# A change to a kernel

A Trainium2 kernel in Tile. Each change is traced through the code before it is run; then its result is given, and at the end why.

## The inputs

From the reference program:

~~~python
D_MODEL = 1024
BATCH = 1
SEQ = 1024
DEPTH = 2
CTX_LEN = 256
GRID_W = 64
D_RWKV = D_MODEL // 2
RWKV_HEAD = 64
N_RWKV_HEADS = D_RWKV // RWKV_HEAD
LORA_W = 64
LORA_A = 64
LORA_G = 128
N_DIR = 2
RWKV_COLS = 3 * D_RWKV + N_DIR * LORA_W + N_DIR * LORA_A + LORA_G
N_MLA_HEADS = 8
QK_NOPE = 64
QK_ROPE = 32
QK_DIM = QK_NOPE + QK_ROPE
V_HEAD = 64
Q_LORA = 384
KV_LORA = 256
MLA_COLS = Q_LORA + KV_LORA + QK_ROPE
IN_COLS = RWKV_COLS + MLA_COLS
D_MIX = D_RWKV + N_MLA_HEADS * V_HEAD
D_FF = 2816
CONV_W = 3
Q_BLOCK = 128
ROPE_BASE = 10000.0
DEEPNORM_ALPHA = (2 * DEPTH) ** 0.25
DEEPNORM_BETA = (8 * DEPTH) ** -0.25
LN_EPS = 1e-5
RMS_EPS = 1e-6
GN_EPS = 64e-5
kernel_name = "hymba_rwkv7_mla_convffn_deepnorm_dit"
F32 = jnp.float32
~~~

The reference program's inputs, by name, type and shape:

~~~text
x: float32 [1, 1024, 1024]
c: float32 [1, 1024]
ctx: float32 [1, 256, 1024]
c_ctx: float32 [1024]
w_ada: float32 [2, 1024, 6144]
b_ada: float32 [2, 6144]
w_in: float32 [2, 1024, 2592]
rwkv_conv: float32 [2, 3, 1920]
w0: float32 [2, 2, 512]
w_b: float32 [2, 2, 64, 512]
a0: float32 [2, 2, 512]
a_b: float32 [2, 2, 64, 512]
g_b: float32 [2, 128, 512]
k_k: float32 [2, 512]
k_a: float32 [2, 512]
r_k: float32 [2, 8, 64]
gn_g: float32 [2, 512]
gn_b: float32 [2, 512]
q_norm_g: float32 [2, 384]
w_uq: float32 [2, 384, 768]
kv_norm_g: float32 [2, 256]
w_ukv: float32 [2, 256, 1024]
w_o: float32 [2, 1024, 1024]
ln1_g: float32 [2, 1024]
ln1_b: float32 [2, 1024]
w_up: float32 [2, 1024, 5632]
ffn_conv_w: float32 [2, 3, 5632]
ffn_conv_b: float32 [2, 5632]
w_down: float32 [2, 2816, 1024]
ln2_g: float32 [2, 1024]
ln2_b: float32 [2, 1024]
~~~

## The kernel

This version passes the check below. Parts that the changes do not touch are left out, as marked.

~~~python
import math
from contextlib import ExitStack
import concourse.bass as bass
import concourse.tile as tile
from concourse import mybir
F32 = mybir.dt.float32
F32R = mybir.dt.float32r
AF = mybir.ActivationFunctionType
ALU = mybir.AluOpType
AX = mybir.AxisListType
PSUM = bass.MemoryType.PSUM
DRAM = bass.MemoryType.DRAM
DEPTH = 2
NLAT = 1024
NCTX = 256
NTOK = NLAT + NCTX
D = 1024
KT = 8
H = 8
NP = 4
# ... lines 21 to 23 left out
RMS_EPS = 1e-6
GN_EPS = 64e-5
QK_SCALE = 96 ** -0.5
C0 = math.exp(-0.5)
SEGS = [(0, 512), (512, 512), (1024, 256)]
CUTS = [(0,), (1,), (2,)]
PV_CONV = 0
PV_W0 = 45
PV_A0 = 53
PV_KK = 61
PV_KA = 65
PV_RK = 69
PV_GNG = 73
PV_GNB = 77
PV_QN = 81
PV_KVN = 84
# ... lines 40 to 42 left out
PV_BA = 294
PV_N = 342
# ... lines 45 to 47 left out
CO_LE = 320
CO_REV = 384
CO_I32 = 448
CO_SEL = 480
CO_ONE = 482
# ... lines 53 to 59 stand in the diff
    return ap.to_broadcast(shape)
def segs_of(need_ctx):
    return SEGS if need_ctx else SEGS[:2]
class Kern:
    def __init__(self, tc, a, out, dbg=None):
# ... lines 65 to 68 left out
    def run(self):
        tc, nc, a = self.tc, self.nc, self.a
        with ExitStack() as st:
            dp = st.enter_context(tc.tile_pool(name="dram", bufs=1, space=DRAM))
            cp = st.enter_context(tc.tile_pool(name="const", bufs=1, reuse_waits="tile"))
            self.cst = cp.tile([128, CO_N], F32, name="cst")
            nc.sync.dma_start(out=self.cst, in_=a["consts"])
            self.ident = self.cst[:, CO_ID:CO_ID + 128]
            self.mhalf = cp.tile([128, 16], F32, name="mhalf")
            nc.vector.memset(self.mhalf, -0.5)
            self.mods = [dp.tile([2, 6, D], F32, name=f"mods{l}") for l in range(DEPTH)]
            self.xres = [dp.tile([NTOK, D], F32, name=f"xres{i}") for i in range(3)]
            self.bkD = [dp.tile([2, 2, NP, 128, NTOK], F32, name=f"bkD{l}") for l in range(DEPTH)]
            self.kkD = [dp.tile([2, 2, NP, 128, NTOK], F32, name=f"kkD{l}") for l in range(DEPTH)]
            self.vtD = [dp.tile([2, NTOK // 128, 128, NP, 128], F32, name=f"vtD{l}") for l in range(DEPTH)]
# ... lines 84 to 88 left out
            self.gD = [dp.tile([NP, 128, NTOK], F32, name=f"gD{l}") for l in range(DEPTH)]
            self.boD = [dp.tile([NP, 128, NTOK], F32, name=f"boD{l}") for l in range(DEPTH)]
# ... lines 91 to 98 left out
            with tc.tile_pool(name="uT0", bufs=1, reuse_waits="tile") as up:
# ... lines 100 to 104 left out
            with tc.tile_pool(name="uT1", bufs=1, reuse_waits="tile") as up:
# ... lines 106 to 111 left out
            with tc.tile_pool(name="uT2", bufs=1, reuse_waits="tile") as up:
# ... lines 113 to 118 left out
    def mod_setup(self, st, bufs, pp):
        tc, nc, a = self.tc, self.nc, self.a
        M = self.M = Ctx()
        M.p = st.enter_context(tc.tile_pool(name="mod", bufs=bufs, reuse_waits="tile"))
        M.pp = pp
        cc = M.p.tile([128, 8, 2], F32, name="cc", bufs=1)
        nc.sync.dma_start(out=cc, in_=a["cc"])
        M.sc = M.p.tile([128, 8, 32], F32, name="sc", bufs=1)
        nc.gpsimd.memset(M.sc, 0.0)
        nc.scalar.activation(M.sc[:, :, 0:2], cc, AF.Silu)
    def mod_tile(self):
        return self.M.p.tile([128, 4, 256], F32, name="wt", tag="wt", bufs=5)
# ... lines 131 to 164 stand in the diff
    def fold(self, l, which, lp, n):
        nc = self.nc
        g, b = [bc(self.pv[lp][:, None, PV_LN + 8 * j:PV_LN + 8 * j + 8], [128, 2, 8]) for j in (2 * n, 2 * n + 1)]
        sh, sc = self.msc[l][:, which], self.msc[l][:, which + 1]
        t = self.msc[l][:, 4]
        nc.vector.tensor_tensor(t, sc, b, op=ALU.mult)
        nc.vector.tensor_tensor(sh, sh, t, op=ALU.add)
        nc.vector.tensor_tensor(sc, sc, g, op=ALU.mult)
    def make_u(self, y, t, l, which, p, pp, eng, uf_bufs=2, dve=False, halves=(0, 1)):
# ... lines 174 to 176 left out
        for hf in halves:
# ... lines 178 to 183 left out
            for j in range(4):
                k = 4 * hf + j
                sh, sc = [self.msc[l][:, which + m, r, k:k + 1] for m in range(2)]
# ... lines 187 to 192 left out
    def first_u(self, p, pp, pj):
        nc, a = self.nc, self.a
        def tile(name, n):
            return p.tile([128, NTOK], F32, name=name, tag="t", bufs=9)[:, :n]
        def load(t):
            x = tile("xt", D)
            nc.sync.dma_start(out=x, in_=self.residual(0, t))
            return x
        k4 = lambda t: t[:, :1024].rearrange("p (k n) -> p k n", k=4)
        spare = [lambda tag=f"{nm}{i}": k4(p.tile([128, NTOK], F32R, name="wt", tag=tag).bitcast(F32))
                 for i in range(3) for nm in ("lh", "ll")]
# ... lines 204 to 210 stand in the diff
                    self.make_u(xt[t], t, 0, 0, p, pp, nc.gpsimd, 2, True, (0,))
        for t in range(10):
            self.make_u(xt[t] if t < 4 else load(t), t, 0, 0, p, pp, nc.gpsimd, 2, True, (1,) if t < 4 else (0, 1))
    def split_w(self, src, n, p):
        nc = self.nc
# ... lines 216 to 222 stand in the diff
            lo = p.tile([128, 512], F32R, name="wlo", tag="wlo")
            nc.vector.tensor_tensor(lo[:, :m], raw[:, :m], hi[:, :m], op=ALU.subtract)
            w.append((hi, lo))
        return w
# ... lines 227 to 238 stand in the diff
        w = [pv[:, wcol + j:wcol + j + 1] for j in range(3)]
        nc.scalar.activation(o[:, f:t], ps[:, f:t], AF.Identity, scale=w[1], bias=0.0 if bias is None else bias)
        for b, e in ((0, NLAT), (NLAT, NTOK)):
            b1, e1 = max(f, b + 1), min(t, e)
            if b1 < e1:
                nc.vector.scalar_tensor_tensor(o[:, b1:e1], ps[:, b1 - 1:e1 - 1], w[0], o[:, b1:e1], op0=ALU.mult, op1=ALU.add)
            b1, e1 = max(f, b), min(t, e - 1)
            if b1 < e1:
                nc.vector.scalar_tensor_tensor(o[:, b1:e1], ps[:, b1 + 1:e1 + 1], w[2], o[:, b1:e1], op0=ALU.mult, op1=ALU.add)
    def in_proj(self, l, up):
# ... lines 249 to 279 stand in the diff
                        h = p.tile([128, NTOK], F32R, name="lh", tag=f"lh{i}")
                        lo = p.tile([128, NTOK], F32R, name="ll", tag=f"ll{i}")
                        nc.scalar.activation(h[:, :n], ps[:, :n], AF.Copy, scale=g)
# ... lines 283 to 298 stand in the diff
                    for t in range(n // 128):
                        nc.tensor.matmul(ps[:, t * 128:(t + 1) * 128], bc(rs[:, t:t + 1], [128, 128]), self.ident,
                                         start=True, stop=True)
                    rb = tmp("rb")
                    nc.scalar.activation(rb[:, :n], ps[:, :n], AF.Copy, scale=scale)
                    return rb
                def times(ps, rb, n):
# ... lines 306 to 316 stand in the diff
                nc.gpsimd.tensor_tensor(kr[:, :NLAT], kr[:, :NLAT], kx[:, :NLAT], op=ALU.add)
                nc.sync.dma_start(out=self.krD[l], in_=kr)
# ... lines 319 to 329 stand in the diff
                    n = 0
                    for k in range(2):
                        for c_, w_ in ((ch, 0), (ch, 1), (cl, 0)):
                            nc.tensor.matmul(ps, c_[k][s][:, o:o + 128], w[k][w_], start=n == 0, stop=n == 5)
                            n += 1
# ... lines 335 to 391 stand in the diff
            nc.gpsimd.memset(rst[:, 0::64], 0.0)
            wb = p.tile([128, 512], F32, name="wb", tag="wb")
            nc.sync.dma_start(out=wb, in_=a["w_b"][l])
            ab = p.tile([128, 512], F32, name="ab", tag="ab")
            nc.sync.dma_start(out=ab, in_=a["a_b"][l])
            hb = p.tile([128, 16], F32, name="hb", tag="hb")
            nc.vector.tensor_scalar(hb, pv[:, PV_W0:PV_W0 + 16], 0.5, None, op0=ALU.mult)
# ... lines 399 to 516 stand in the diff
        self.wo = [None] * 8
        for k in range(N_EARLY - 1, -1, -1):
            self.wo[k] = [wp.tile([128, D], F32R, name=f"{nm}{k}") for nm in ("lo", "hi")][::-1]
        with self.tc.tile_pool(name=f"or{l}", bufs=2, side="right", reuse_waits="tile") as p:
            for k in range(N_EARLY):
                self.split_wo(l, k, p, "raw")
    def split_wo(self, l, k, p, tag):
        nc = self.nc
        hi, lo = self.wo[k]
        for o in (0, 512):
            cols = slice(o, o + 512)
            raw = p.tile([128, 512], F32, name="raw", tag=tag)
# ... lines 529 to 531 left out
    def mixer(self, l, wst):
        tc = self.tc
        with ExitStack() as st:
            R = self.R = Ctx()
            R.pp = st.enter_context(tc.tile_pool(name=f"Rp{l}", bufs=2, space=PSUM, reuse_waits="tile"))
            R.pq = st.enter_context(tc.tile_pool(name=f"Rq{l}", bufs=1, space=PSUM, reuse_waits="tile"))
            self.attn_setup(l, st)
            self.rwkv_setup(l, st)
            need_ctx = l < DEPTH - 1
# ... lines 541 to 563 left out
    def rwkv_setup(self, l, st):
        tc, nc = self.tc, self.nc
        R = self.R
        R.p = st.enter_context(tc.tile_pool(name=f"R{l}", bufs=1, reuse_waits="tile"))
        R.sr = ExitStack()
        R.pr = R.sr.enter_context(tc.tile_pool(name=f"Q{l}", bufs=1, side="right", reuse_waits="tile"))
        R.eps = R.p.tile([128, 1], F32, name="eps")
        nc.gpsimd.memset(R.eps, GN_EPS)
        R.st = {}
# ... lines 573 to 582 left out
        nc, R, p, pp, pv = self.nc, self.R, self.R.p, self.R.pp, self.pv[l]
# ... lines 584 to 590 left out
        sq = tile("sq", "kb")
# ... lines 592 to 594 left out
        nc.scalar.activation(sq, var, AF.Ln, bias=R.eps, scale=1.0 / 64)
        nc.scalar.activation(sq, sq, AF.Exp, scale=-0.5)
        nc.gpsimd.tensor_tensor(y, y, bc(pv[:, None, PV_GNG:PV_GNG + 4, None], [128, 2, NP, 64]), op=ALU.mult)
        nc.vector.tensor_tensor(y, y, sq, op=ALU.mult)
# ... lines 599 to 603 left out
    def rwkv_prep(self, l, i):
        nc = self.nc
        R = self.R
        p, pp, cst = R.pr, R.pp, self.cst
        need_ctx = l < DEPTH - 1
        AB = p.tile([128, 16, 64], F32, name="AB", tag="AB", bufs=2)
        half = [slice(0, 64), slice(64, 128)]
# ... lines 611 to 661 left out
    def rwkv_inv(self, l, i, AB):
        nc = self.nc
        R = self.R
        p, pp, cst = R.pr, R.pp, self.cst
# ... lines 666 to 680 left out
            tmp = p.tile([128, 152], F32, name="tmp", tag="tmp")
# ... lines 682 to 694 left out
        pp, cst = R.pp, self.cst
        AB, TD = R.inv
        X = R.X[i % 2]
        ps = R.pq.tile([128, 16, 32], F32, name="p1", tag="q")
# ... lines 699 to 704 left out
        ps = R.pq.tile([128, 16, 32], F32, name="p2", tag="q")
# ... lines 706 to 714 left out
        p, pp = R.p, R.pq
        X = R.X[i % 2]
        half = [slice(0, 64), slice(64, 128)]
# ... lines 718 to 727 left out
        ps = psum()
# ... lines 729 to 733 left out
        ps = psum()
# ... lines 735 to 779 left out
    def attn_setup(self, l, st):
# ... lines 781 to 783 left out
        A.p = st.enter_context(tc.tile_pool(name=f"A{l}", bufs=1, reuse_waits="tile"))
        A.ps = st.enter_context(tc.tile_pool(name=f"As{l}", bufs=1, space=PSUM, reuse_waits="tile"))
        A.pp = st.enter_context(tc.tile_pool(name=f"Ap{l}", bufs=1, space=PSUM, reuse_waits="tile"))
# ... lines 787 to 793 left out
                raw = p.tile([128, NTOK], F32, name="raw", tag="P", bufs=3)[0:96]
                nc.sync.dma_start(out=raw[0:64], in_=self.kD[l][2 * h + e])
                nc.sync.dma_start(out=raw[64:96], in_=self.krD[l])
                k = p.tile([96, 2, NTOK], F32R, name="ka", tag=f"ka{e}")
# ... lines 798 to 802 left out
        raw = p.tile([96, 2, 128], F32, name="qr", tag="qr", bufs=2)
# ... lines 804 to 808 left out
        k0 = key_segs[0][0]
        nk = NTOK - k0
# ... lines 811 to 847 left out
        half = [slice(0, 64), slice(64, 128)]
# ... lines 849 to 888 left out
        stt = p.tile([128, 2, 6], F32, name="bn", tag="bn", bufs=2)
# ... lines 890 to 903 left out
    def out_proj(self, l, up, wst):
        tc, nc, a = self.tc, self.nc, self.a
        need_ctx = l < DEPTH - 1
        self.alloc_u(up)
        with ExitStack() as st:
            p = st.enter_context(tc.tile_pool(name=f"op{l}", bufs=2, reuse_waits="tile"))
            pp = st.enter_context(tc.tile_pool(name=f"opp{l}", bufs=2, space=PSUM, side="right", reuse_waits="tile"))
            wp = wst.enter_context(tc.tile_pool(name=f"ox{l}", bufs=1, side="right", reuse_waits="tile"))
# ... lines 912 to 921 left out
                self.wo[k] = [wp.tile([128, D], F32R, name=f"{nm}{k}") for nm in ("lo", "hi")][::-1]
# ... lines 923 to 944 left out
                    ps = pp.tile([128, 512], F32, name="ps", tag="ps")
# ... lines 946 to 957 left out
    def ffn(self, l, up):
        tc, nc, a = self.tc, self.nc, self.a
        last = l == DEPTH - 1
        nt = 8 if last else 10
        segs = (0, 1) if last else (0, 1, 2)
        n = nt * 128
        pv = self.pv[l]
        ng = FF_T // 2
        with ExitStack() as st:
            ap = st.enter_context(tc.tile_pool(name=f"fa{l}", bufs=1, reuse_waits="tile"))
            acc = [ap.tile([128, D], F32, name=f"acc{t}") for t in range(nt)]
            fp = st.enter_context(tc.tile_pool(name=f"ff{l}", bufs=1, reuse_waits="tile"))
            pd = st.enter_context(tc.tile_pool(name=f"ffd{l}", bufs=2, space=PSUM, side="right", reuse_waits="tile"))
# ... lines 971 to 981 left out
                        raw = p.tile([128, 512], F32, name="raw", tag="raw", bufs=2)
# ... lines 983 to 985 left out
                        lo = p.tile([128, 512], F32R, name="lo", tag="ulo", bufs=3 if last else 2)
# ... lines 987 to 1013 left out
                    raw = fp.tile([128, 512], F32, name="raw", tag="raw")
# ... lines 1015 to 1019 left out
                    lo = fp.tile([128, 512], F32R, name="lo", tag="dlo", bufs=8)
# ... lines 1021 to 1039 left out
            with ExitStack() as s2:
                p = s2.enter_context(tc.tile_pool(name=f"fu{l}", bufs=1, reuse_waits="tile"))
                pj = s2.enter_context(tc.tile_pool(name=f"ffp{l}", bufs=2, space=PSUM, reuse_waits="tile"))
# ... lines 1043 to 1051 left out
            p = st.enter_context(tc.tile_pool(name=f"fl{l}", bufs=2, reuse_waits="tile"))
            pp = st.enter_context(tc.tile_pool(name=f"flp{l}", bufs=2, space=PSUM, side="right", reuse_waits="tile"))
# ... lines 1054 to 1080 left out
    L = DEPTH
# ... lines 1082 to 1089 left out
    x1, x2 = base + np.arange(0, 32, 2), base + np.arange(1, 32, 2)
    cols = np.concatenate([np.arange(base), np.tile(np.concatenate([x1, x2, x2, x1]), 2)])
# ... lines 1092 to 1096 left out
    pv = [
        feat(f["rwkv_conv"], 3).reshape(L, 128, -1),
        feat(f["w0"], 2).transpose(0, 1, 3, 2).reshape(L, 128, -1),
        feat(f["a0"], 2).transpose(0, 1, 3, 2).reshape(L, 128, -1),
        feat(f["k_k"], 1).reshape(L, 128, -1),
        feat(f["k_a"], 1).reshape(L, 128, -1),
# ... lines 1103 to 1146 left out
    col = np.tile(np.arange(64, dtype=np.float32), rows)
# ... lines 1148 to 1150 left out
    r["rope"] = np.stack([np.tile(cos, (8, 1)), np.tile(sin, (8, 1)), np.tile(np.concatenate([-sin, sin]), (4, 1))])
# ... lines 1152 to 1168 left out
~~~

## The check

Each version is built for the chip and then run in the instruction-level simulator with its race detector on. The run must end, and the outputs must be finite and agree with the reference within bounds. A version can fail by a data race, a semaphore race, a deadlock, NaN or inf, wrong values, a read of memory that it has not written, or a refusal by the build. The simulator fills memory that was never written with NaN and refuses most reads of bytes that still belong to an earlier tile. Tile gives a tile its slot at its first write; tiles of one tag take their slots in the order in which the code first writes them, while other ready work may be reordered; a deadlock over slots is found when the kernel is built. The race detector takes semaphore waits and drains, with what follows from them, as order. Queue order serves between TensorE's matmuls and transposes, except in the row-tile case below; on another engine it does not order a compute instruction's write after an earlier compute instruction's read, whatever the distance. It also counts as data races, when nothing orders them, two engines on one PSUM bank and 32-partition quadrant, reads included; two matmuls from different row tiles of one tiling mode into one bank and quadrant; and two Pool instructions in which different Q7 cores both read or both write the same 16 partitions, the cores being counted from each operand's start partition. A wait on an engine's compute instruction covers its earlier compute instructions. Most reads of SBUF or PSUM bytes last written under another tensor's name are refused, padding included.

## Change 1, to the kernel above

~~~diff
--- before.py
+++ after.py
@@ -53,7 +53,7 @@
 CO_H0 = 483
 CO_N = 486
 N_EARLY = 7
-NT = 13
+NT = 17
 class Ctx:
     pass
 def bc(ap, shape):
@@ -131,34 +131,40 @@
     def modulation(self, l, ch, wtile=None, pj=None):
         nc, a, M = self.nc, self.a, self.M
         cols = slice(ch * 256, (ch + 1) * 256)
-        wt = []
-        for k4 in range(2):
-            w = (wtile or self.mod_tile)()
-            nc.sync.dma_start(out=w, in_=a["w_ada"][l, ch, :, 4 * k4:4 * k4 + 4])
-            wt.append(w)
-        ps = M.pp.tile([128, 512], F32, name="ps", tag="sm")
-        for k in range(8):
-            r = 32 * (k % 4)
-            nc.tensor.matmul(ps[r:r + 32, :256], M.sc[:, k, :], wt[k // 4][:, k % 4, :], start=k < 4, stop=k >= 4)
-        ev = M.p.tile([128, 256], F32, name="ev", tag="ev", bufs=2)
-        nc.vector.tensor_copy(ev, ps[:, :256])
-        sel = self.cst[:, CO_SEL:CO_SEL + 2]
-        s = ch // 4
-        pt = pj.tile([128, 1536], F32, name="pt", tag="pj") if pj else M.pp.tile([128, 512], F32, name="pt", tag="sm")
-        if s in (2, 5):
-            mt = M.p.tile([2, 256], F32, name="mt", tag="mt", bufs=2)
-            nc.sync.dma_start(out=mt, in_=a["b_ada"][l:l + 1, cols].to_broadcast([2, 256]))
-            nc.tensor.matmul(pt[0:2, :256], sel, ev, start=True, stop=True)
-            nc.vector.tensor_tensor(mt, pt[0:2, :256], mt, op=ALU.add)
-            nc.sync.dma_start(out=self.mods[l].rearrange("r s d -> r (s d)")[:, cols], in_=mt)
-            return
-        for i in range(2):
-            nc.tensor.matmul(pt[:, 2 * i:2 * i + 2], ev[:, i * 128:(i + 1) * 128], sel, start=True, stop=True)
-        k = 2 * (ch % 4)
-        dst = self.msc[l][:, s - s // 3, :, k:k + 2]
-        b = bc(self.pv[l][:, None, PV_BA + 2 * ch:PV_BA + 2 * ch + 2], [128, 2, 2])
-        nc.vector.scalar_tensor_tensor(dst, pt[:, 0:4].rearrange("p (k r) -> p r k", r=2), float(s in (1, 4)), b,
-                                       op0=ALU.add, op1=ALU.add)
+        wt, evs = [], []
+        def loads():
+            for k4 in range(2):
+                w = (wtile or self.mod_tile)()
+                nc.sync.dma_start(out=w, in_=a["w_ada"][l, ch, :, 4 * k4:4 * k4 + 4])
+                wt.append(w)
+        def sums():
+            ps = M.pp.tile([128, 512], F32, name="ps", tag="sm")
+            for k in range(8):
+                r = 32 * (k % 4)
+                nc.tensor.matmul(ps[r:r + 32, :256], M.sc[:, k, :], wt[k // 4][:, k % 4, :], start=k < 4, stop=k >= 4)
+            ev = M.p.tile([128, 256], F32, name="ev", tag="ev", bufs=2)
+            nc.vector.tensor_copy(ev, ps[:, :256])
+            evs.append(ev)
+        def results():
+            ev = evs[0]
+            sel = self.cst[:, CO_SEL:CO_SEL + 2]
+            s = ch // 4
+            pt = pj.tile([128, 1536], F32, name="pt", tag="pj") if pj else M.pp.tile([128, 512], F32, name="pt", tag="sm")
+            if s in (2, 5):
+                mt = M.p.tile([2, 256], F32, name="mt", tag="mt", bufs=2)
+                nc.sync.dma_start(out=mt, in_=a["b_ada"][l:l + 1, cols].to_broadcast([2, 256]))
+                nc.tensor.matmul(pt[0:2, :256], sel, ev, start=True, stop=True)
+                nc.vector.tensor_tensor(mt, pt[0:2, :256], mt, op=ALU.add)
+                nc.sync.dma_start(out=self.mods[l].rearrange("r s d -> r (s d)")[:, cols], in_=mt)
+                return
+            for i in range(2):
+                nc.tensor.matmul(pt[:, 2 * i:2 * i + 2], ev[:, i * 128:(i + 1) * 128], sel, start=True, stop=True)
+            k = 2 * (ch % 4)
+            dst = self.msc[l][:, s - s // 3, :, k:k + 2]
+            b = bc(self.pv[l][:, None, PV_BA + 2 * ch:PV_BA + 2 * ch + 2], [128, 2, 2])
+            nc.vector.scalar_tensor_tensor(dst, pt[:, 0:4].rearrange("p (k r) -> p r k", r=2), float(s in (1, 4)), b,
+                                           op0=ALU.add, op1=ALU.add)
+        return loads, sums, results
     def alloc_u(self, up):
         self.U = [[up.tile([128, KT, n], F32R, name=f"u{hl}{s}", tag=f"u{hl}{s}") for hl in range(2)] for s, (_, n) in enumerate(SEGS)]
         self.uh, self.ul = [[[self.U[s][hl][:, k] for s in range(3)] for k in range(KT)] for hl in range(2)]
@@ -204,7 +210,8 @@
         spare += 5 * [self.mod_tile] + 5 * [lambda: k4(tile("wt", NTOK))]
         xt = []
         for i, ch in enumerate((0, 4, 1, 5, 2, 6, 3, 7)):
-            self.modulation(0, ch, lambda: spare.pop(0)(), pj)
+            for step in self.modulation(0, ch, lambda: spare.pop(0)(), pj):
+                step()
             if i == 3:
                 xt = [load(t) for t in range(4)]
                 for t in range(4):
@@ -216,7 +223,7 @@
         w = []
         for o in range(0, n, 512):
             m = min(512, n - o)
-            raw = p.tile([128, 512], F32, name="raw", tag="raw")
+            raw = p.tile([128, 512], F32, name="raw", tag="raw", bufs=3)
             nc.sync.dma_start(out=raw[:, :m], in_=src[:, o:o + m])
             hi = p.tile([128, 512], F32R, name="whi", tag="whi")
             nc.scalar.activation(hi[:, :m], raw[:, :m], AF.Copy)
@@ -227,12 +234,19 @@
     def project(self, ps, w, uh, ul, segs):
         nc = self.nc
         nk = len(uh)
+        gaps = sum(-(-nk // 4) if SEGS[s][1] > 256 else 1 for s in segs)
         for s in segs:
             o, n = SEGS[s]
             for k in range(nk):
                 wh, wl = [x[:, (k % 4) * 128:(k % 4 + 1) * 128] for x in w[k // 4]]
                 for j, (ww, u) in enumerate(((wh, uh), (wh, ul), (wl, uh))):
                     nc.tensor.matmul(ps[:, o:o + n], ww, u[k][s], start=k == 0 and j == 0, stop=k == nk - 1 and j == 2)
+                if k == nk - 1 or (k % 4 == 3 and n > 256):
+                    self.between(-(-len(self.queue) // gaps))
+                    gaps -= 1
+    def between(self, n):
+        for _ in range(min(n, len(self.queue))):
+            self.queue.pop(0)()
     def conv(self, o, ps, wcol, pv, nctx, bias=None, part=None):
         nc = self.nc
         f, t = part or (0, NTOK if nctx else NLAT)
@@ -249,31 +263,59 @@
         tc, nc, a = self.tc, self.nc, self.a
         need_ctx = l < DEPTH - 1
         pv = self.pv[l]
+        segs = (0, 1, 2) if need_ctx else (0, 1)
+        nr = NTOK if need_ctx else NLAT
+        ALL = (0, 1, 2)
+        queue = self.queue = []
         with ExitStack() as st:
-            wp = st.enter_context(tc.tile_pool(name=f"iw{l}", bufs=3, side="right", reuse_waits="tile"))
+            wp = st.enter_context(tc.tile_pool(name=f"iw{l}", bufs=4, side="right", reuse_waits="tile"))
             pj = st.enter_context(tc.tile_pool(name=f"ipj{l}", bufs=2, space=PSUM, reuse_waits="tile"))
             sm = st.enter_context(tc.tile_pool(name=f"ism{l}", bufs=2, space=PSUM, reuse_waits="tile"))
-            todo = []
             if l == 0:
                 self.alloc_u(up)
-                self.mod_setup(st, 2, sm)
-                todo = [(0, ch) for ch in range(8, 24)] + [(1, ch) for ch in range(24)]
-            def col(j, segs):
-                w = self.split_w(a["w_in"][l, j], D, wp)
+            lp = st.enter_context(tc.tile_pool(name=f"il{l}", bufs=1, reuse_waits="tile"))
+            lw, la = [lp.tile([128, NTOK], F32, name=nm) for nm in ("lw", "la")]
+            ws = [a["w_in"][l, j] for j in (18, 19, 20)] + [a["w_uk"][l, j] for j in range(NP)] + [a["w_uv"][l]]
+            ws += [a["w_in"][l, j] for j in (15, 16, 17, 12, 13)] + [a["w_uq"][l, j] for j in range(6)]
+            for q in range(NP):
+                ws += [a["w_in"][l, j] for j in ([4 + q, q, 14, 8 + q] if q == NP - 1 else [4 + q, q, 8 + q])]
+            ws.append(a["g_b"][l])
+            ahead = []
+            def weights():
+                for _ in range(2 - len(ahead)):
+                    if ws:
+                        w = ws.pop(0)
+                        ahead.append(self.split_w(w, w.shape[-1], wp))
+                return ahead.pop(0)
+            def col(segs):
+                w = weights()
                 ps = pj.tile([128, 1536], F32, name="pj", tag="pj")
                 self.project(ps, w, self.uh, self.ul, segs)
                 return ps
-            with tc.tile_pool(name=f"iq{l}", bufs=1, reuse_waits="tile") as p:
+            with ExitStack() as s2:
+                if l == 0:
+                    self.mod_setup(s2, 2, sm)
+                p = s2.enter_context(tc.tile_pool(name=f"iq{l}", bufs=1, reuse_waits="tile"))
                 def tmp(name, dt=F32, rows=128):
                     return p.tile([rows, NTOK], dt, name=name, tag="t", bufs=9)
                 if l == 0:
                     self.first_u(p, sm, pj)
-                def latent(js, gcol, segs, n):
-                    nt, m = n // 128, len(js)
+                todo = [(0, ch) for ch in range(8, 24)] + [(1, ch) for ch in range(24)] if l == 0 else []
+                mods = [self.modulation(*m) for m in todo]
+                steps = [m[0] for m in mods[:2]]
+                for i, m in enumerate(mods):
+                    steps += [m[1]] + [x[0] for x in mods[i + 2:i + 3]] + [m[2]]
+                share = -(-len(steps) // 17)
+                def some():
+                    queue.extend(steps[:share])
+                    del steps[:share]
+                def latent(nj, gcol, segs, n):
+                    nt = n // 128
                     hs, ls = [], []
-                    ssp = sm.tile([128, 512], F32, name="ssp", tag="sm")
-                    for i, j in enumerate(js):
-                        ps = col(j, segs)
+                    ss = p.tile([128, 16], F32, name="ss", tag="ss", bufs=2)
+                    for i in range(nj):
+                        some()
+                        ps = col(segs)
                         g = pv[:, gcol + i:gcol + i + 1]
                         sq = tmp("sq")
                         nc.scalar.activation(sq[:, :n], ps[:, :n], AF.Square)
@@ -283,16 +325,21 @@
                         nc.vector.scalar_tensor_tensor(lo[:, :n], ps[:, :n], g, h[:, :n], op0=ALU.mult, op1=ALU.subtract)
                         hs.append([h[:, o:o + k] for o, k in SEGS])
                         ls.append([lo[:, o:o + k] for o, k in SEGS])
-                        for t in range(nt):
-                            nc.tensor.matmul(ssp[:, i * nt + t:i * nt + t + 1], sq[:, t * 128:(t + 1) * 128],
-                                             self.cst[:, CO_ONE:CO_ONE + 1], start=True, stop=True)
-                    ss = p.tile([128, 32], F32, name="ss", tag="ss")
-                    nc.vector.tensor_copy(ss[:, :m * nt], ssp[:, :m * nt])
-                    for i in range(1, m):
-                        nc.vector.tensor_tensor(ss[:, :nt], ss[:, :nt], ss[:, i * nt:(i + 1) * nt], op=ALU.add)
-                    nc.vector.tensor_scalar(ss[:, :nt], ss[:, :nt], 1.0 / (128 * m), RMS_EPS, op0=ALU.mult, op1=ALU.add)
+                        def sums(i=i, sq=sq):
+                            ssp = sm.tile([128, 512], F32, name="ssp", tag="sm")
+                            for t in range(nt):
+                                nc.tensor.matmul(ssp[:, t:t + 1], sq[:, t * 128:(t + 1) * 128], self.cst[:, CO_ONE:CO_ONE + 1],
+                                                 start=True, stop=True)
+                            if i:
+                                nc.vector.tensor_tensor(ss[:, :nt], ss[:, :nt], ssp[:, :nt], op=ALU.add)
+                            else:
+                                nc.vector.tensor_copy(ss[:, :nt], ssp[:, :nt])
+                        queue.append(sums)
                     rs = p.tile([128, 16], F32, name="rs", tag="rs", bufs=2)
-                    nc.gpsimd.tensor_tensor(rs[:, :nt], ss[:, :nt], self.mhalf[:, :nt], op=ALU.pow)
+                    def root():
+                        nc.vector.tensor_scalar(ss[:, :nt], ss[:, :nt], 1.0 / (128 * nj), RMS_EPS, op0=ALU.mult, op1=ALU.add)
+                        nc.gpsimd.tensor_tensor(rs[:, :nt], ss[:, :nt], self.mhalf[:, :nt], op=ALU.pow)
+                    queue.append(root)
                     return hs, ls, rs
                 def along(rs, n, scale=1.0):
                     ps = pj.tile([128, 1536], F32, name="rbp", tag="pj")
@@ -306,11 +353,12 @@
                     t = tmp("tm")
                     nc.vector.tensor_tensor(t[:, :n], ps[:, :n], rb[:, :n], op=ALU.mult)
                     return t
-                ch, cl, rs = latent((18, 19), PV_KVN, (0, 1, 2), NTOK)
+                ch, cl, rs = latent(2, PV_KVN, ALL, NTOK)
                 kr, kx = tmp("kr", rows=32), tmp("kx", rows=32)
                 nc.sync.dma_start(out=kr[:, :NLAT], in_=a["rope"][0, 0:32])
                 nc.sync.dma_start(out=kx[:, :NLAT], in_=a["rope"][2, 0:32])
-                ps = col(20, (0, 1, 2))
+                some()
+                ps = col(ALL)
                 nc.vector.tensor_tensor(kx[:, :NLAT], ps[32:64, :NLAT], kx[:, :NLAT], op=ALU.mult)
                 nc.vector.tensor_tensor(kr[:, :NLAT], ps[0:32, :NLAT], kr[:, :NLAT], op=ALU.mult)
                 nc.scalar.activation(kr[:, NLAT:], ps[0:32, NLAT:NTOK], AF.Copy)
@@ -319,11 +367,12 @@
                 rb = along(rs, NTOK)
                 kd = self.kD[l]
                 for pr in range(NP):
-                    w = self.split_w(a["w_uk"][l, pr], 256, wp)
+                    w = weights()
                     ps = pj.tile([128, 1536], F32, name="pj", tag="pj")
-                    self.project(ps, w, ch, cl, (0, 1, 2))
+                    some()
+                    self.project(ps, w, ch, cl, ALL)
                     nc.sync.dma_start(out=kd[2 * pr:2 * pr + 2].rearrange("h r t -> (h r) t"), in_=times(ps, rb, NTOK))
-                w = self.split_w(a["w_uv"][l], 1024, wp)
+                w = weights()
                 for t in range(NTOK // 128):
                     s, o = (t // 4, (t % 4) * 128)
                     ps = sm.tile([128, 512], F32, name="vps", tag="sm")
@@ -335,57 +384,46 @@
                     v = tmp("v")[:, :512]
                     nc.scalar.activation(v, ps, AF.Copy, scale=rs[:, t:t + 1])
                     nc.sync.dma_start(out=self.vD[l][t], in_=v)
-                segs = (0, 1, 2) if need_ctx else (0, 1)
-                nq = NTOK if need_ctx else NLAT
                 qd = self.qD[l]
-                ch, cl, rs = latent((15, 16, 17), PV_QN, segs, nq)
-                def queries():
-                    rb = along(rs, nq, -QK_SCALE)
-                    xs = []
-                    for j in range(6):
-                        w = self.split_w(a["w_uq"][l, j], 384, wp)
-                        ps = pj.tile([128, 1536], F32, name="pj", tag="pj")
-                        self.project(ps, w, ch, cl, segs)
-                        t = times(ps, rb, nq)
-                        if j < 4:
-                            nc.sync.dma_start(out=qd[2 * j:2 * j + 2, 0:64, :nq], in_=t[:, :nq])
-                        else:
-                            xs.append(t)
-                    x1, x2 = xs
-                    cosT, sinT, t = tmp("cosT"), tmp("sinT"), tmp("t2")
-                    L = slice(0, NLAT)
-                    nc.sync.dma_start(out=cosT[:, L], in_=a["rope"][0])
-                    nc.sync.dma_start(out=sinT[:, L], in_=a["rope"][1])
-                    nc.gpsimd.tensor_tensor(t[:, L], x1[:, L], sinT[:, L], op=ALU.mult)
-                    nc.vector.tensor_tensor(x1[:, L], x1[:, L], cosT[:, L], op=ALU.mult)
-                    nc.vector.tensor_tensor(sinT[:, L], x2[:, L], sinT[:, L], op=ALU.mult)
-                    nc.vector.tensor_tensor(x1[:, L], x1[:, L], sinT[:, L], op=ALU.subtract)
-                    nc.gpsimd.tensor_tensor(x2[:, L], x2[:, L], cosT[:, L], op=ALU.mult)
-                    nc.vector.tensor_tensor(x2[:, L], x2[:, L], t[:, L], op=ALU.add)
-                    for i, o in enumerate((x1, x2)):
-                        nc.sync.dma_start(out=qd[:, 64 + 16 * i:80 + 16 * i, :nq], in_=o[:, :nq])
-                queries()
+                ch, cl, rs = latent(3, PV_QN, segs, nr)
+                for j, (x, f) in enumerate(((lw, AF.Tanh), (la, AF.Copy))):
+                    some()
+                    ps = col(ALL)
+                    o = tmp("o")
+                    self.conv(o, ps, PV_CONV + 3 * (12 + j), pv, True)
+                    nc.scalar.activation(x, o, f)
+                cosT, sinT = tmp("cosT"), tmp("sinT")
+                L = slice(0, NLAT)
+                nc.sync.dma_start(out=cosT[:, L], in_=a["rope"][0])
+                nc.sync.dma_start(out=sinT[:, L], in_=a["rope"][1])
+                rb = along(rs, nr, -QK_SCALE)
+                xs = []
+                for j in range(6):
+                    w = weights()
+                    ps = pj.tile([128, 1536], F32, name="pj", tag="pj")
+                    some()
+                    self.project(ps, w, ch, cl, segs)
+                    t = times(ps, rb, nr)
+                    if j < 4:
+                        nc.sync.dma_start(out=qd[2 * j:2 * j + 2, 0:64, :nr], in_=t[:, :nr])
+                    else:
+                        xs.append(t)
+                self.between(len(queue))
+                x1, x2 = xs
+                t = tmp("t2")
+                nc.vector.tensor_tensor(t[:, L], x1[:, L], sinT[:, L], op=ALU.mult)
+                nc.vector.tensor_tensor(x1[:, L], x1[:, L], cosT[:, L], op=ALU.mult)
+                nc.vector.tensor_tensor(sinT[:, L], x2[:, L], sinT[:, L], op=ALU.mult)
+                nc.vector.tensor_tensor(x1[:, L], x1[:, L], sinT[:, L], op=ALU.subtract)
+                nc.vector.tensor_tensor(x2[:, L], x2[:, L], cosT[:, L], op=ALU.mult)
+                nc.vector.tensor_tensor(x2[:, L], x2[:, L], t[:, L], op=ALU.add)
+                for i, o in enumerate((x1, x2)):
+                    nc.sync.dma_start(out=qd[:, 64 + 16 * i:80 + 16 * i, :nr], in_=o[:, :nr])
             p = st.enter_context(tc.tile_pool(name=f"ip{l}", bufs=1, reuse_waits="tile"))
             def tmp(name, dt=F32):
                 return p.tile([128, NTOK], dt, name=name, tag="t", bufs=NT)
-            def gates(o, n):
-                nc.scalar.activation(o[:, :n], o[:, :n], AF.Tanh, scale=0.5)
-                nc.gpsimd.tensor_scalar(o[:, :n], o[:, :n], 0.5, 0.5, op0=ALU.mult, op1=ALU.add)
-                h, lo = tmp("gh", F32R), tmp("gl", F32R)
-                nc.scalar.activation(h[:, :n], o[:, :n], AF.Copy)
-                nc.vector.tensor_tensor(lo[:, :n], o[:, :n], h[:, :n], op=ALU.subtract)
-                w = self.split_w(a["g_b"][l], 512, wp)
-                parts = [[[x[:, so:so + sn] for so, sn in SEGS]] for x in (h, lo)]
-                for q in range(NP):
-                    ps = pj.tile([128, 1536], F32, name="pj", tag="pj")
-                    wq = [[x[:, q * 128:(q + 1) * 128] for x in w[0]]]
-                    self.project(ps, wq, *parts, range(3 if need_ctx else 2))
-                    g = tmp("g")
-                    nc.scalar.activation(g[:, :n], ps[:, :n], AF.Copy)
-                    nc.sync.dma_start(out=self.gD[l][q, :, :n], in_=g[:, :n])
             half = [slice(0, 64), slice(64, 128)]
             chunks = lambda t: t.rearrange("p (c t) -> p c t", t=64)
-            nr = NTOK if need_ctx else NLAT
             blk = self.cst[:, CO_BLK:CO_BLK + 128]
             rst = p.tile([128, NTOK // 2], F32, name="rst", tag="rst")
             nc.gpsimd.memset(rst, 1.0)
@@ -399,118 +437,149 @@
             ka = p.tile([128, 8], F32, name="ka", tag="ka")
             nc.vector.tensor_scalar(ka[:, 0:4], pv[:, PV_KA:PV_KA + 4], 0.5, None, op0=ALU.mult)
             nc.vector.tensor_scalar(ka[:, 4:8], pv[:, PV_KA:PV_KA + 4], -0.5, 1.0, op0=ALU.mult, op1=ALU.add)
-            lw, la = [p.tile([128, NTOK], F32, name=nm, tag=nm) for nm in ("lw", "la")]
             E = [p.tile([128, NTOK // 64, 65], F32, name=f"E{d}", tag=f"E{d}") for d in range(2)]
             for d in range(2):
                 nc.gpsimd.memset(E[d][:, :, 0:1], 1.0)
-            made = iter(range(15))
-            def column(j, full=True):
-                n = NTOK if full else NLAT
-                ps = col(j, (0, 1, 2) if full else (0, 1))
-                i = next(made)
-                for m in todo[len(todo) * i // 15:len(todo) * (i + 1) // 15]:
-                    self.modulation(*m)
-                o = tmp("o")
-                self.conv(o, ps, PV_CONV + 3 * j, pv, full)
-                return o[:, :n]
             def blocks(x, n, use):
-                for so, sn in SEGS[:3 if n > NLAT else 2]:
+                def one(so, sn):
                     ps = sm.tile([128, 512], F32, name="bs", tag="sm")
                     nc.tensor.matmul(ps[:, :sn], blk, x[:, so:so + sn], start=True, stop=True)
                     use(ps[:, :sn], slice(so, so + sn))
-            def key(q):
-                o = column(4 + q)
-                kcol = pv[:, PV_KK + q:PV_KK + q + 1]
-                sq = tmp("sq")
+                return [lambda s=s: one(*s) for s in SEGS[:3 if n > NLAT else 2]]
+            def key(c, q):
+                o, kcol = c["k"], pv[:, PV_KK + q:PV_KK + q + 1]
+                sq = c["kk"] = tmp("sq")
                 nc.scalar.activation(sq, o, AF.Square, scale=kcol)
-                blocks(sq, NTOK, lambda ps, s: nc.vector.tensor_scalar(sq[:, s], ps, 1e-24, None, op0=ALU.max))
-                nc.scalar.activation(sq, sq, AF.Ln)
-                nc.scalar.activation(sq, sq, AF.Exp, scale=-0.5)
-                nc.vector.scalar_tensor_tensor(sq, o, kcol, sq, op0=ALU.mult, op1=ALU.mult)
-                return o, sq
-            def value(q):
-                o = column(8 + q)
-                oc = tmp("oc")
-                blocks(o, NTOK, lambda ps, s: nc.vector.scalar_tensor_tensor(oc[:, s], ps, -1.0 / 64, o[:, s], op0=ALU.mult,
-                                                                             op1=ALU.add))
-                ocr = tmp("ocr")
-                nc.scalar.activation(ocr, oc[:, ::-1], AF.Copy)
-                for d, x in enumerate((oc, ocr)):
-                    vt = tmp("vt")
-                    for t in range(0, NTOK // 128, 4):
-                        m = min(4, NTOK // 128 - t)
-                        ps = sm.tile([128, 512], F32, name="vtp", tag="sm")
-                        for k in range(m):
-                            nc.tensor.transpose(ps[:, k * 128:(k + 1) * 128], x[:, (t + k) * 128:(t + k + 1) * 128], self.ident)
-                        nc.scalar.activation(vt[:, t * 128:(t + m) * 128], ps[:, :m * 128], AF.Copy)
-                    nc.sync.dma_start(out=self.vtD[l][d, :, :, q].rearrange("s p f -> p s f"),
-                                      in_=vt.rearrange("p (s f) -> p s f", f=128))
-                return o
-            def lora(w, x, bcol, q, d):
-                t = tmp("lt")
-                b = bcol + 4 * d + q
-                for so, sn in SEGS:
-                    ps = sm.tile([128, 512], F32, name="lo", tag="sm")
-                    nc.tensor.matmul(ps[:, :sn], w[half[d], q * 128:(q + 1) * 128], x[half[d], so:so + sn], start=True, stop=True)
-                    dst = t[:, NTOK - so - sn:NTOK - so] if d else t[:, so:so + sn]
-                    nc.scalar.activation(dst, ps[:, sn - 1::-1] if d else ps[:, :sn], AF.Tanh, bias=hb[:, b:b + 1], scale=0.5)
-                return t
-            def operands(q, d, k, kk, r):
-                rv = (lambda t: t[:, ::-1]) if d else (lambda t: t)
-                Ls, ta = lora(wb, lw, 0, q, d), lora(ab, la, 8, q, d)
-                nc.scalar.activation(Ls, Ls, AF.Copy, scale=0.5, bias=0.5)
-                for t in (0, NTOK // 2):
+                ss = blocks(sq, NTOK, lambda ps, s: nc.vector.tensor_scalar(sq[:, s], ps, 1e-24, None, op0=ALU.max))
+                return ss + [lambda: nc.scalar.activation(sq, sq, AF.Ln),
+                             lambda: nc.scalar.activation(sq, sq, AF.Exp, scale=-0.5),
+                             lambda: nc.vector.scalar_tensor_tensor(sq, o, kcol, sq, op0=ALU.mult, op1=ALU.mult)]
+            def value(c, q):
+                o, oc = c["v"], tmp("oc")
+                mu = blocks(o, NTOK, lambda ps, s: nc.vector.scalar_tensor_tensor(oc[:, s], ps, -1.0 / 64, o[:, s], op0=ALU.mult,
+                                                                                  op1=ALU.add))
+                ocr, vts = tmp("ocr"), {}
+                def part(d, t):
+                    x = ocr if d else oc
+                    if t == 0:
+                        vts[d] = tmp("vt")
+                    m = min(4, NTOK // 128 - t)
+                    ps = sm.tile([128, 512], F32, name="vtp", tag="sm")
+                    for k in range(m):
+                        nc.tensor.transpose(ps[:, k * 128:(k + 1) * 128], x[:, (t + k) * 128:(t + k + 1) * 128], self.ident)
+                    nc.scalar.activation(vts[d][:, t * 128:(t + m) * 128], ps[:, :m * 128], AF.Copy)
+                    if t == 8:
+                        nc.sync.dma_start(out=self.vtD[l][d, :, :, q].rearrange("s p f -> p s f"),
+                                          in_=vts[d].rearrange("p (s f) -> p s f", f=128))
+                return mu + [lambda: nc.scalar.activation(ocr, oc[:, ::-1], AF.Copy)] + \
+                    [lambda d=d, t=t: part(d, t) for d in range(2) for t in (0, 4, 8)]
+            def ranks(c, q, d):
+                out = []
+                for nm, w, x, bcol in (("L", wb, lw, 0), ("a", ab, la, 8)):
+                    b = bcol + 4 * d + q
+                    def one(so, sn, nm=nm, w=w, x=x, b=b):
+                        if so == 0:
+                            c[nm, d] = tmp("lt")
+                        t = c[nm, d]
+                        ps = sm.tile([128, 512], F32, name="lo", tag="sm")
+                        nc.tensor.matmul(ps[:, :sn], w[half[d], q * 128:(q + 1) * 128], x[half[d], so:so + sn], start=True, stop=True)
+                        dst = t[:, NTOK - so - sn:NTOK - so] if d else t[:, so:so + sn]
+                        nc.scalar.activation(dst, ps[:, sn - 1::-1] if d else ps[:, :sn], AF.Tanh, bias=hb[:, b:b + 1], scale=0.5)
+                    out += [lambda s=s, one=one: one(*s) for s in SEGS]
+                def scan(t):
+                    Ls = c["L", d]
+                    if t == 0:
+                        nc.scalar.activation(Ls, Ls, AF.Copy, scale=0.5, bias=0.5)
                     s = slice(t, t + NTOK // 2)
                     nc.vector.tensor_tensor_scan(Ls[:, s], rst, Ls[:, s], 0.0, op0=ALU.mult, op1=ALU.add)
-                nc.scalar.activation(E[d][:, :, 1:65], chunks(Ls), AF.Exp, scale=-C0)
-                nc.scalar.activation(Ls, Ls, AF.Exp, scale=C0)
-                for f, t, n in ((0, 0, 20),) if d else ((16, 0, 4), (0, 4, 16)):
-                    nc.scalar.activation(self.pc[l][:, t:t + n, d, q], E[d][:, f:f + n, 64], AF.Copy)
-                kd = tmp("kd")
-                nc.scalar.activation(kd, ta, AF.Identity, scale=ka[:, q:q + 1], bias=ka[:, 4 + q:5 + q])
-                o = tmp("kx")
-                nc.vector.tensor_tensor(chunks(o), chunks(rv(kk)), E[d][:, :, 0:64], op=ALU.mult)
-                nc.sync.dma_start(out=self.kkD[l][d, 0, q], in_=o)
-                nc.vector.scalar_tensor_tensor(ta, ta, 1.0, rv(kk), op0=ALU.add, op1=ALU.mult)
-                nc.vector.tensor_tensor(kd, kd, rv(k), op=ALU.mult)
-                o = tmp("rx")[:, :nr]
-                Er = E[d][:, ::-1, 64:0:-1] if d else E[d][:, :, 1:65]
-                nc.vector.tensor_tensor(chunks(o), chunks(r), Er[:, :nr // 64], op=ALU.mult)
-                nc.sync.dma_start(out=self.kkD[l][d, 1, q, :, :nr], in_=o)
-                nc.vector.scalar_tensor_tensor(ta, ta, 0.5, Ls, op0=ALU.mult, op1=ALU.mult)
-                nc.sync.dma_start(out=self.bkD[l][d, 1, q], in_=ta)
-                nc.vector.tensor_tensor(Ls, kd, Ls, op=ALU.mult)
-                nc.sync.dma_start(out=self.bkD[l][d, 0, q], in_=Ls)
-                return kd
-            def bonus(q, kds, r, v):
-                kb, k1 = kds[0][:, :nr], kds[1][:, ::-1][:, :nr]
-                nc.vector.tensor_tensor(kb, kb, k1, op=ALU.add)
-                nc.vector.scalar_tensor_tensor(kb, kb, pv[:, PV_RK + q:PV_RK + q + 1], r, op0=ALU.mult, op1=ALU.mult)
-                return kb
-            def bonus2(q, kb, v):
-                blocks(kb, nr, lambda ps, s: nc.vector.tensor_tensor(kb[:, s], ps, v[:, s], op=ALU.mult))
-                nc.scalar.activation(kb, kb, AF.Identity, bias=pv[:, PV_GNB + q:PV_GNB + q + 1])
-                nc.sync.dma_start(out=self.boD[l][q, :, :nr], in_=kb)
-            nc.scalar.activation(lw, column(12), AF.Tanh)
-            nc.scalar.activation(la, column(13), AF.Copy)
-            old = None
-            for q in range(NP + 1):
-                if q < NP:
-                    k, kk = key(q)
+                def decay():
+                    Ls = c["L", d]
+                    nc.scalar.activation(E[d][:, :, 1:65], chunks(Ls), AF.Exp, scale=-C0)
+                    nc.scalar.activation(Ls, Ls, AF.Exp, scale=C0)
+                    for f, t, n in ((0, 0, 20),) if d else ((16, 0, 4), (0, 4, 16)):
+                        nc.scalar.activation(self.pc[l][:, t:t + n, d, q], E[d][:, f:f + n, 64], AF.Copy)
+                def keys():
+                    kd = c["kd", d] = tmp("kd")
+                    nc.scalar.activation(kd, c["a", d], AF.Identity, scale=ka[:, q:q + 1], bias=ka[:, 4 + q:5 + q])
+                return out[:3] + [lambda: scan(0)] + out[3:5] + [lambda: scan(NTOK // 2)] + out[5:] + [decay, keys]
+            def operands(c, q, d):
+                rv = (lambda t: t[:, ::-1]) if d else (lambda t: t)
+                k, kk, r, Ls, ta, kd = c["k"], c["kk"], c["r"], c["L", d], c["a", d], c["kd", d]
+                tt, stt = nc.vector.tensor_tensor, nc.vector.scalar_tensor_tensor
+                def kx():
+                    o = tmp("kx")
+                    tt(chunks(o), chunks(rv(kk)), E[d][:, :, 0:64], op=ALU.mult)
+                    nc.sync.dma_start(out=self.kkD[l][d, 0, q], in_=o)
+                def rx():
+                    o = tmp("rx")[:, :nr]
+                    Er = E[d][:, ::-1, 64:0:-1] if d else E[d][:, :, 1:65]
+                    tt(chunks(o), chunks(r), Er[:, :nr // 64], op=ALU.mult)
+                    nc.sync.dma_start(out=self.kkD[l][d, 1, q, :, :nr], in_=o)
+                def b2():
+                    stt(ta, ta, 0.5, Ls, op0=ALU.mult, op1=ALU.mult)
+                    nc.sync.dma_start(out=self.bkD[l][d, 1, q], in_=ta)
+                def k2():
+                    tt(Ls, kd, Ls, op=ALU.mult)
+                    nc.sync.dma_start(out=self.bkD[l][d, 0, q], in_=Ls)
+                return [kx, rx, lambda: tt(kd, kd, rv(k), op=ALU.mult), k2,
+                        lambda: stt(ta, ta, 1.0, rv(kk), op0=ALU.add, op1=ALU.mult), b2]
+            def bonus(c, q):
+                kb, k1 = c["kd", 0][:, :nr], c["kd", 1][:, ::-1][:, :nr]
+                return [lambda: nc.vector.tensor_tensor(kb, kb, k1, op=ALU.add),
+                        lambda: nc.vector.scalar_tensor_tensor(kb, kb, pv[:, PV_RK + q:PV_RK + q + 1], c["r"],
+                                                               op0=ALU.mult, op1=ALU.mult)]
+            def bonus2(c, q):
+                kb = c["kd", 0][:, :nr]
+                def out():
+                    nc.scalar.activation(kb, kb, AF.Identity, bias=pv[:, PV_GNB + q:PV_GNB + q + 1])
+                    nc.sync.dma_start(out=self.boD[l][q, :, :nr], in_=kb)
+                return blocks(kb, nr, lambda ps, s: nc.vector.tensor_tensor(kb[:, s], ps, c["v"][:, s], op=ALU.mult)) + [out]
+            def weave(x, y):
+                r = [((i + 0.5) / len(v), j, f) for j, v in enumerate((x, y)) for i, f in enumerate(v)]
+                return [f for _, _, f in sorted(r, key=lambda e: e[:2])]
+            def convolved(j, ps, full):
+                o = tmp("o")
+                self.conv(o, ps, PV_CONV + 3 * j, pv, full)
+                return o[:, :NTOK if full else NLAT]
+            old = ps = None
+            for q in range(NP):
+                c = {}
+                if old:
+                    old["v"] = convolved(8 + q - 1, ps, True)
+                    queue += weave(operands(old, q - 1, 1) + bonus(old, q - 1), value(old, q - 1))
                 else:
-                    og = column(14, need_ctx)
-                if old:
-                    q0, k0, kk0, v0, r0, kd0 = old
-                    kb = bonus(q0, [kd0, operands(q0, 1, k0, kk0, r0)], r0, v0)
-                if q == NP:
-                    gates(og, nr)
-                    bonus2(q0, kb, v0)
-                    break
-                v = value(q)
-                if old:
-                    bonus2(q0, kb, v0)
-                r = column(q, need_ctx)
-                old = q, k, kk, v, r, operands(q, 0, k, kk, r)
+                    queue += ranks(c, q, 0)
+                ps = col(ALL)
+                c["k"] = convolved(4 + q, ps, True)
+                queue += weave(bonus2(old, q - 1) + ranks(c, q, 0), key(c, q)) if old else key(c, q)
+                ps = col(segs)
+                c["r"] = convolved(q, ps, need_ctx)
+                queue += weave(operands(c, q, 0), ranks(c, q, 1))
+                if q == NP - 1:
+                    ps = col(segs)
+                    og = convolved(14, ps, need_ctx)
+                    nc.scalar.activation(og, og, AF.Tanh, scale=0.5)
+                    nc.scalar.activation(og, og, AF.Copy, scale=0.5, bias=0.5)
+                    gh, gl = tmp("gh", F32R)[:, :nr], tmp("gl", F32R)[:, :nr]
+                    nc.scalar.activation(gh, og, AF.Copy)
+                    nc.vector.tensor_tensor(gl, og, gh, op=ALU.subtract)
+                ps = col(ALL)
+                old = c
+            old["v"] = convolved(8 + NP - 1, ps, True)
+            rest = weave(operands(old, q, 1) + bonus(old, q), value(old, q))
+            w = weights()
+            parts = [[[x[:, so:so + sn] for so, sn in SEGS[:len(segs)]]] for x in (gh, gl)]
+            for i in range(NP):
+                queue += rest[:8]
+                del rest[:8]
+                ps = pj.tile([128, 1536], F32, name="pj", tag="pj")
+                wq = [[x[:, i * 128:(i + 1) * 128] for x in w[0]]]
+                self.project(ps, wq, *parts, segs)
+                g = tmp("g")
+                nc.scalar.activation(g[:, :nr], ps[:, :nr], AF.Copy)
+                nc.sync.dma_start(out=self.gD[l][i, :, :nr], in_=g[:, :nr])
+            queue += rest + bonus2(old, q)
+            self.between(len(queue))
     def load_wo(self, l, st):
         nc = self.nc
         wp = st.enter_context(self.tc.tile_pool(name=f"ow{l}", bufs=1, side="right", reuse_waits="tile"))
~~~

### Trace

1. The diff in order.
   - `NT` 13 to 17: slots of tag `t` in pool `ip`.
   - `modulation` is cut into `loads`, `sums`, `results`. Tags `wt`, `sm`, `ev`, `mt`, and `pj` where `pj` is passed.
   - `first_u` runs the three steps at once.
   - `split_w`: `raw` gets `bufs=3`.
   - `project` calls queued closures between matmuls through `between`.
   - `in_proj`: `iw` bufs 4, new pool `il` with `lw`, `la`, the list `ws` with `weights()`, and the mod pool moved into `s2`.
   - `latent`: one `ssp` per column, `ss` [128,16], `root` queued.
   - Queries inlined, with columns 12 and 13 moved before them. Two rope products go from GpSimd to Vector.
   - `blocks`, `key`, `value`, `ranks`, `operands`, `bonus`, `bonus2` return step lists. The main loop weaves them, and the gates move.

2. Does `project` always empty the queue? For `nk=8` and three segments, `gaps` = 2+2+1 = 5. The condition fires at k=3 and k=7 for each 512 segment and at k=7 for the 256 one, which makes 5. The last call has `gaps` = 1 and pops everything. For nk of 1, 2 or 3, one firing per segment matches `-(-nk // 4)` = 1. `gaps` never divides at 0.

3. Do the modulation steps finish while pool `mod` is open? Steps: 2 + 40 + 38 + 40 = 120, and `share` = ceil(120/17) = 8. `some()` is called 2+1+4+3+2+6 = 18 times, so the list is empty after 15. `self.between(len(queue))` follows inside `s2`. For `wt`, loads of two mods hold 4 of 5 slots; `sums` of mod i frees 2 before loads i+2. Only one `ev` is live at a time. The order holds.

4. Weights against `ws`: calls are 18, 19, 20, four `w_uk`, `w_uv`, 15 to 17, 12, 13, six `w_uq`, then per q the columns 4+q, q, (14 at q=3), 8+q, and last `g_b`. The list has the same order. At a call the next matrix is written while the returned one is pending: 2+2 = 4 `whi` tiles in 4 slots, the previous matrix having had its last use in the code.

5. `latent`: `sums` binds `i` and `sq` as defaults. For the two KV columns, `sums` 1 and `root` are queued and drained by column 20 before `along(rs)`. For Q they drain in column 12. `rs` is written before it is read. PSUM stays at 2×3 + 2 = 8 banks, and queued matmuls use `sm` banks, never the open group's bank.

6. Space. Pool `ip` phase in bytes per partition: U 81920, tag `t` 87040, `rst` 2560, `wb`/`ab` 4096, E 10400, `il` 10240, `iw` 11×2048 = 22528, which is 218784. The passing version had 81920 + 66560 + 2560 + 4096 + 10400 + 10240 + 18432 + 25600 (mod: 20480 + 1024 + 64 + ev 2048 + mt 2048, less rounding) = about 219.8 KB with the same constants, so the new phase is smaller. The earlier phase grows by 4096 for `iw` and 10240 for `il`: U 81920, `il` 10240, `iw` 22528, mod about 25664, nine `t` 46080 and six `lh`/`ll` 30720 give about 217.2 KB plus `make_u` tiles, whose lines are left out. That total cannot be formed.

7. Tag `t` slots in `ip`. Worst point is the gate loop after q=3: kd0, k, kk, r, L1, a1, kd1, v, gh, gl are 10; `oc`, `ocr`, `vt`, `kx`, `rx`, `g` bring it to 16, under 17. In the middle (q=1, first column): kd0, k, kk, r, L1, a1, kd1, v, oc, ocr, vt and kx or rx, about 13. No slot cycle shows.

8. Do the dictionary reads find their keys? `operands(c, q, 0)` reads `c["L", 0]`, `c["kd", 0]` after `col(segs)` drained `ranks(c, q, 0)`; `kk` is set eagerly by `key`. `bonus(old, …)` reads `c["kd", 1]` after column 8+q drained `ranks(c, q, 1)`. All present.

9. Is E overwritten too early? `decay` for d=0 of q=1 runs in the column after `k`, while `kx` and `rx` of q=0, d=0 were emitted during column 8. For d=1, `operands(old, 0, 1)` is emitted in q=1's first column, and `ranks(c, 1, 1)` only after `r`. The reads precede the overwrite in code order, and Tile tracks the dependency.

10. `ranks`: three L segments, `scan(0)`, two a segments, `scan(NTOK // 2)`, one a segment, `decay`, `keys`. `scan(0)` scales the whole `Ls`, then scans 0:640; the other scans 640:1280. `decay` fills E and then leaves `Ls` = exp(C0·scan). This equals the old sequence.

11. `operands`: is the arithmetic order kept? The old code ran `ta = (ta+1)*kk`, `kd *= k`, then
    `nc.vector.scalar_tensor_tensor(ta, ta, 0.5, Ls, op0=ALU.mult, op1=ALU.mult)`, and only after that `nc.vector.tensor_tensor(Ls, kd, Ls, op=ALU.mult)`.
    The new list is `[kx, rx, lambda: tt(kd, kd, rv(k), op=ALU.mult), k2, lambda: stt(ta, ta, 1.0, rv(kk), ...), b2]`. `k2` does `tt(Ls, kd, Ls, op=ALU.mult)`, in place. `b2` does `stt(ta, ta, 0.5, Ls, ...)` two entries later.
    Both closures hold the same `Ls` = `c["L", d]`.

12. Could the weave put `b2` before `k2`? `weave` sorts by (i+0.5)/len within each list. With `operands` alone (6 entries) `k2` has 3.5/6 and `b2` 5.5/6; with `bonus` appended (8 entries) 3.5/8 and 5.5/8. `k2` is always emitted first. Nothing between them rewrites `Ls`: the interleaved `ranks(c, q, 1)` writes `c["L", 1]`, another tile. The dependency Tile records is therefore a read after `k2`'s write.

13. Trip q=0, d=0: `Ls` holds e^(C0·s). `k2` makes it kd·e^(C0·s) and sends it to `bkD[l][0, 0, 0]`, correct. `b2` then stores 0.5·(ta+1)·kk·kd·e^(C0·s) in `bkD[l][0, 1, 0]`, with an extra factor kd = k·(…), per element. The same holds for d=1 and for every q to 3, in both layers. `bkD` index 1 is the removal operand of the recurrence, so the state update is scaled by the key, different per channel and token, sign included.

14. Remaining: `bonus` follows `k2` in its list, so `kd` is read before being summed, as before. The rope products moved to Vector have both inputs in SBUF from partition 0. `value` covers columns by t=0, 4, 8 with m=4, 4, 2.

15. Weighing. No order, slot or PSUM fault appears, and the earlier phase's space stays unformed. The operand with the extra factor is certain on every schedule and finite in form. A changed recurrence coefficient should move the outputs well past the bounds; overflow through an unstable state is possible but less likely. The forecast is finite wrong values.

Verdict before the run: it gives wrong values (chance of passing: 3 in 100).

### Result

The version produced NaN or inf.

~~~text
NonfiniteError: q_5477 has 43 nonfinite elements, 0.06561279296875%
~~~

## Trying a fix

Step 11 found it. 43 elements at 0.06561279296875% make 65536, the size of a [128, 2, NP, 64] tile such as `psum()` makes under the name `q`, so `q_5477` is likely the recurrence overflowing. A repair must run `b2` before `k2`.

~~~diff
--- before.py
+++ after.py
@@ -522,6 +522,6 @@
                     tt(Ls, kd, Ls, op=ALU.mult)
                     nc.sync.dma_start(out=self.bkD[l][d, 0, q], in_=Ls)
-                return [kx, rx, lambda: tt(kd, kd, rv(k), op=ALU.mult), k2,
-                        lambda: stt(ta, ta, 1.0, rv(kk), op0=ALU.add, op1=ALU.mult), b2]
+                return [kx, rx, lambda: stt(ta, ta, 1.0, rv(kk), op0=ALU.add, op1=ALU.mult), b2,
+                        lambda: tt(kd, kd, rv(k), op=ALU.mult), k2]
             def bonus(c, q):
                 kb, k1 = c["kd", 0][:, :nr], c["kd", 1][:, ::-1][:, :nr]
~~~

`b2` now reads `Ls` as `decay` left it, and `k2` overwrites it last, still before `bonus` changes `kd`. The list keeps six entries, so `weave` places the same number of steps and no tile is added. `kk` and `ta` come free earlier, `k` later by two entries, and `Ls` at the same entry, so slot pressure should not grow. The remaining risk is a second numerical fault hidden behind the nonfinite values; none shows in the printed lines. Chance of passing: 90 in 100.

The patched version passed the check.

The pass confirms that `b2` ahead of `k2` cures the fault, and the finite outputs agree with the reference; the patched version was not run on a chip. It does not confirm through which left-out lines of the recurrence the overflow came. That a repair "must run `b2` before `k2`" was too strict: `k2` could also write its product to a tile of its own and leave `Ls` for `b2`. No step, overlap or part of the change is given up, and no other printed place shows the same slip.

## Why change 1 failed

The rule comes from the code: an in-place write must follow the last use of the old value. Tile's dependencies follow program order, so they preserve a wrong order as faithfully as a right one. Before the change, only the order of the lines in `operands` protected `Ls`: its product into `ta` came before its overwrite. A chip would execute the same wrong program and be harmed too (not run).

The trace in hindsight. Steps 11 to 13 found the fault and the extra factor. Step 15 went wrong in its forecast: it expected finite wrong values and called overflow "less likely". It named an unstable state, but did not weigh which bounds the coefficient had lost. Step 8 is loose about which column drains the steps: at q=0 the first column already drains `ranks(c, q, 0)`, and at q=3 column 14 drains `ranks(c, q, 1)`. The reads come later in both cases, so its conclusion holds.

The printed code pointed the other way. `key` clamps at `1e-24`, then applies `Ln` and `Exp` with `scale=-0.5`, which points to a normalised `kk`. The 0.5 in `b2`, with `ta` a `Tanh` output plus 1, keeps the gate between 0 and 1. These bounds likely keep repeated state updates from growing. The factor `k` has neither bound and enters that coefficient at each of the 1280 tokens, so overflow deserved more weight. The lines that apply the coefficient are left out, so the path from the extra factor to the nonfinite elements stays an inference.

The recounted figures stand: 120 modulation steps, a share of 8, 18 calls of `some()` and 218784 bytes. The trace named no second fault, and the pass showed none.

To carry over. When a change reorders steps that share an in-place buffer, check that each reader of the old value still precedes the overwrite, or give the new value a buffer of its own. If the wrong value is a coefficient of a recurrence over many tokens, ask whether the state stays bounded before forecasting finite wrong values.
